# A change to a kernel

A Trainium2 kernel in raw Bass. Each change is traced through the code before it is run; then its result is given, and at the end why.

## The inputs

From the reference program:

~~~python
D_MODEL = 1024
BATCH = 1
SEQ = 1024
DEPTH = 2
DEC_BATCH = 8
DEC_SEQ = 1
PAST_LEN = 1024
PAGE_SIZE = 128
N_MIXERS = 2
N_CONV_LAYERS = (DEPTH + 1) // 2
N_ATTN_LAYERS = DEPTH // 2
CONV_WIDTH = 31
N_HEADS = 16
N_KV_HEADS = 4
HEAD_DIM = D_MODEL // N_HEADS
GROUP = N_HEADS // N_KV_HEADS
ROT_DIM = HEAD_DIM // 4
ROPE_THETA = 500000.0
WINDOW = 128
BLOCK = 128
D_FF = 11 * D_MODEL // 4
FFN_CONV_WIDTH = 3
EPS = 1e-6
kernel_name = "hybrid_conformer_conv_swa_sink_convffn_step"
_drawn_inputs = setup_inputs
def setup_inputs(seed: int = 0) -> dict:
    key = jax.random.key(seed)
    ks = jax.random.split(key, 26)
    def nrm(k, shape, scale=1.0):
        return jax.random.normal(k, shape, jnp.float32) * scale
    buf = min(WINDOW, PAST_LEN)
    qkv_w = (N_HEADS + 2 * N_KV_HEADS) * HEAD_DIM
    return {
        "x_prompt": nrm(ks[0], (BATCH, SEQ, D_MODEL)),
        "x_sample": nrm(ks[1], (DEC_BATCH, DEC_SEQ, D_MODEL)),
        "state_conv": nrm(ks[2], (N_CONV_LAYERS, DEC_BATCH, CONV_WIDTH - 1, D_MODEL), 0.5),
        "cache_k": nrm(ks[3], (N_ATTN_LAYERS, DEC_BATCH, buf, N_KV_HEADS, HEAD_DIM)),
        "cache_v": nrm(ks[4], (N_ATTN_LAYERS, DEC_BATCH, buf, N_KV_HEADS, HEAD_DIM)),
        "state_ffn": nrm(ks[5], (DEPTH, DEC_BATCH, FFN_CONV_WIDTH - 1, D_FF)),
        "norm_mix": 1.0 + nrm(ks[6], (DEPTH, D_MODEL), 0.01),
        "norm_ffn": 1.0 + nrm(ks[7], (DEPTH, D_MODEL), 0.01),
        "norm_final": 1.0 + nrm(ks[8], (D_MODEL,), 0.01),
        "conv_w_pw1": nrm(ks[9], (N_CONV_LAYERS, D_MODEL, 2 * D_MODEL), D_MODEL ** -0.5),
        "conv_b_pw1": nrm(ks[10], (N_CONV_LAYERS, 2 * D_MODEL), 0.01),
        "conv_w_dw": nrm(ks[11], (N_CONV_LAYERS, CONV_WIDTH, D_MODEL), CONV_WIDTH ** -0.5),
        "conv_b_dw": nrm(ks[12], (N_CONV_LAYERS, D_MODEL), 0.01),
        "conv_ln_g": 1.0 + nrm(ks[13], (N_CONV_LAYERS, D_MODEL), 0.01),
        "conv_ln_b": nrm(ks[14], (N_CONV_LAYERS, D_MODEL), 0.01),
        "conv_w_pw2": nrm(ks[15], (N_CONV_LAYERS, D_MODEL, D_MODEL), D_MODEL ** -0.5),
        "conv_b_pw2": nrm(ks[16], (N_CONV_LAYERS, D_MODEL), 0.01),
        "attn_w_qkv": nrm(ks[17], (N_ATTN_LAYERS, D_MODEL, qkv_w), D_MODEL ** -0.5),
        "attn_sinks": nrm(ks[18], (N_ATTN_LAYERS, N_HEADS), 0.5),
        "attn_w_o": nrm(ks[19], (N_ATTN_LAYERS, N_HEADS * HEAD_DIM, D_MODEL), (N_HEADS * HEAD_DIM) ** -0.5),
        "ffn_w_in": nrm(ks[20], (DEPTH, D_MODEL, 2 * D_FF), D_MODEL ** -0.5),
        "ffn_w_dw": nrm(ks[21], (DEPTH, FFN_CONV_WIDTH, D_FF), FFN_CONV_WIDTH ** -0.5),
        "ffn_b_dw": nrm(ks[22], (DEPTH, D_FF), 0.01),
        "ffn_w_down": nrm(ks[23], (DEPTH, D_FF, D_MODEL), D_FF ** -0.5),
    }
def setup_inputs(seed=0):
    import zlib
    import numpy as np
    out = dict(_drawn_inputs(seed))
    spreads = {}
    factors = {'norm_mix': 4.711,
     'norm_ffn': 5.08,
     'norm_final': 34.863,
     'conv_b_pw1': 5.357,
     'conv_b_dw': 4.128,
     'conv_ln_g': 7.02,
     'conv_ln_b': 8.0,
     'conv_b_pw2': 4.699,
     'attn_sinks': 64.0,
     'ffn_b_dw': 8.0}
    for name, (base, spread) in spreads.items():
        noise = np.random.default_rng([zlib.crc32(name.encode()), seed]).standard_normal(out[name].shape)
        drawn = base * np.exp(spread * noise) if base else spread * noise
        out[name] = __import__('jax').numpy.asarray(drawn.astype(out[name].dtype))
    for name, factor in factors.items():
        out[name] = (out[name] * factor).astype(out[name].dtype)
    return out
~~~

## The kernel

This version passes the check below. Parts that the changes do not touch are left out, as marked.

~~~python
from contextlib import ExitStack, contextmanager
import numpy as np
import concourse.bass as bass
from concourse import mybir
F32 = mybir.dt.float32
F32R = mybir.dt.float32r
ALU = mybir.AluOpType
ACT = mybir.ActivationFunctionType
AX = mybir.AxisListType.X
P = 128
D = 1024
KT = D // P
# ... lines 13 to 17 left out
BANK = 512
NB = SEQ // P
F = 2816
FT = F // P
CW = 31
HIST = CW - 1
NPH = 4
PCH = P // NPH
TPP = T // NPH
SPP = SEQ // NPH
# ... lines 28 to 32 left out
HT = T // 2
QC = HT // 2
KP = KT // 2
ND = 2
NU = 7
FA = FT - ND
UA = NU * FA
NPAIR = FA // 2
NG = NPAIR // 2
NSET = 2 * NG
UB = NU * NSET
UL = UA + UB + KT
LSETS = FA + NSET
MM_BEFORE = [28, 60]
ORDER = [(0, 0), (1, 0), (1, 1), (0, 1)] + [(i, x) for i in range(2, 7) for x in range(2)]
PLACE = {ix: r for r, ix in enumerate(ORDER)}
# ... lines 49 to 51 left out
HD = 64
GROUP = 4
# ... lines 54 to 91 left out
class Count:
# ... lines 93 to 100 left out
    def at(self, back=0):
        assert self.n - back > 0, "no wait is for less than one signal"
# ... lines 103 to 116 left out
def build(nc, a):
    ctx = ExitStack()
    with ctx:
        def sb(name, shape, dt=F32, stack=ctx):
            return stack.enter_context(nc.sbuf_tensor(name, shape, dt))
        def sem(name):
            return ctx.enter_context(nc.semaphore(name))
# ... lines 124 to 128 left out
        X = sb("X", [P, KT, T])
        XD = nc.dram_tensor("x_spill", (P, KT, T), F32, kind="Internal").ap()
        MD = nc.dram_tensor("mid_spill", (NPAIR, 7, P, HT), F32, kind="Internal").ap()
        MDF = nc.dram_tensor("first_mid_spill", (ND, P, T), F32, kind="Internal").ap()
        with ExitStack() as s:
            WF = sb("WF", [P, 2, 2, D], F32, s)
# ... lines 135 to 138 left out
        FPAR = sb("FPAR", [P, 2 * NFR, FT])
# ... lines 140 to 145 left out
        with ExitStack() as s:
            sb("skip_tiles_0_1", [P, 2, WKP], F32, s)
            GS = sb("GS", [P, 2, WKP], F32R, s)
# ... lines 149 to 159 left out
        GKEEP = sb("GKEEP", [P, 2, FT, 2 + NS])
# ... lines 161 to 183 left out
        with ExitStack() as s:
            H = sb("H", [P, 2, KT, T], F32R, s)
# ... lines 186 to 193 left out
        PS = ctx.enter_context(nc.psum_tensor("PS", [P, 8, BANK], F32))
# ... lines 195 to 226 left out
        def quad(l, e, i):
            n = l * LSETS + e
# ... lines 229 to 233 left out
        def down_quad(l, v):
            q = (0, 2, 1, 3)[v % 4]
            sets = (l + 1) * LSETS // (1 if q < 3 else 2)
# ... lines 237 to 251 left out
        BY_DVE = [(g, i, j) for g in range(NG) for i in range(7) for j in range(2) if i not in BY_POOL.get(g, ())]
        BY_POOL_IN_ORDER = [(g, i, j) for g in BY_POOL for i in BY_POOL[g] for j in range(2)]
        EVEN, T13, T2M = X[:, 6, 0:T], X[:, 7, 0:T], WK[:, 3, BANK:BANK + HT]
# ... lines 255 to 262 left out
        def tile(t, m, lo=0, hi=T):
            if isinstance(m, int):
                return t[:, m, lo:hi]
            return t[:, bass.ds(m, 1), lo:hi].rearrange("p a b -> p (a b)")
# ... lines 267 to 322 left out
        s_m0 = sem("first_tile_summed")
        s_m0r = sem("first_tile_mean_ready")
        s_d = sem("conv_shifted")
        s_sqc = sem("conv_squared")
        s_cs = sem("conv_summed")
        s_ln = sem("layer_norm_sums_done")
        s_mu = sem("mean_ready")
        s_var = sem("variance_ready")
        s_cg = sem("upper_tiles_centred")
        s_conv = sem("conv_done")
        s_g = sem("gate_rows")
        s_t2 = sem("last_tap")
        s_gc = sem("gate_conv")
        s_silu = sem("silu_ready")
# ... lines 337 to 343 stand in the diff
        s_fl = [sem(f"first_mid_loaded{t}") for t in range(ND)]
        s_mh = sem("operand_hi")
        s_mid = sem("operand_split")
        s_mip = sem("operand_split_by_pool")
        s_bd = sem("block_product_done")
        s_br = sem("block_product_added")
        s_q = [sem(f"raw_quarter_loaded{q}") for q in range(5)]
        s_us = sem("weight_sum_ready")
        s_uh = sem("weight_unit_hi")
        s_ul = sem("weight_unit_ready")
        s_ud = sem("product_done")
        s_p1 = sem("first_product_copied")
        s_p5 = sem("fifth_product_copied")
        s_p6 = sem("sixth_product_copied")
# ... lines 358 to 367 left out
        s_kvh = sem("kv_hi")
        s_kv = sem("kv_ready")
# ... lines 370 to 379 left out
        s_pt = sem("probs_turned")
        s_pth = sem("probs_hi")
# ... lines 382 to 436 left out
        def _(sp):
            ready = Count()
            n = [0]
            def load(src_halves, slot):
# ... lines 441 to 443 left out
                for h, src in enumerate(src_halves):
                    dst = RAW[h * HD:(h + 1) * HD, slot, :]
                    dst = dst.rearrange("p (k n) -> p k n", k=src.shape[-2])
                    sp.dma_start(dst, src).then_inc(s_raw[slot], 16)
# ... lines 448 to 451 left out
            def quarter(signal, q, src):
                for h in range(2):
                    dst = raw_quad(q)[h * HD:(h + 1) * HD, 0:src.shape[1] * P].rearrange("p (k n) -> p k n", k=src.shape[1])
                    sp.dma_start(dst, src[h * HD:(h + 1) * HD]).then_inc(signal, 16)
            def set_quarter(l, e, i):
                q, _ = quad(l, e, i)
                if e < FA:
                    col = (ND + e) * P + (F if i >= 2 else 0)
                    quarter(s_q[q], q, w_quads[l][i % 2, :, :, col:col + P])
                elif e < LSETS:
                    g, h = (e - FA) // 2, (e - FA) % 2
                    f0, c0 = ND + 4 * g + i % 2, (4 * h + 2 * (i // 2)) * P
                    for hp in range(2):
                        rows = slice(hp * HD, (hp + 1) * HD)
                        dst = raw_quad(q)[rows].rearrange("p (j n) -> p j n", j=2)
                        sp.dma_start(dst, w_dn[l][rows, f0:f0 + 3:2, c0:c0 + 2 * P]).then_inc(s_q[q], 16)
                else:
                    down_quarter(l, (0, 2, 1, 3)[i])
            def down_quarter(l, v):
                q, _ = down_quad(l, v)
                quarter(s_q[q], q, w_dn[l][:, 0:ND, v * P:(v + 1) * P])
            def store_mid(l, f):
                sp.wait_ge(s_m, l * FT + f + 1)
# ... lines 475 to 490 stand in the diff
                    sp.dma_start(first_mid(t, 1, True), MDF[t]).then_inc(s_fl[t], 16)
            def gate_rows_out(l):
                sp.wait_ge(s_gkt, 3 * (l + 1))
                sp.dma_start(a["new_ffn_prompt"][l, 0], GROWS[0:2, 0:F]).then_inc(s_gks, 16)
                sp.dma_start(a["new_ffn_sample"][l, :, 1, :], GROWS[2:2 + NS, 0:F]).then_inc(s_gks, 16)
            MM = WK[:, 6, 0:T]
            def ffn(l):
                for f in range(ND):
                    load(halves(w_in[l], f * P), 0)
                    load(halves(w_in[l], f * P + F), 1)
                sp.wait_ge(s_w, ready.at(1))
                set_quarter(l, 0, 0)
                set_quarter(l, 0, 1)
                store_mid(l, 0)
                sp.wait_ge(s_w, ready.at())
                set_quarter(l, 0, 2)
                set_quarter(l, 0, 3)
                sp.wait_ge(s_sum, 2 if l == 0 else 4)
                set_quarter(l, 1, 3)
                sp.dma_start(XD[:, 6:8, :], X[:, 6:8, :]).then_inc(s_xst, 16)
# ... lines 511 to 526 stand in the diff
                        set_quarter(l, e + 1, 0)
                        set_quarter(l, e + 1, 2)
                        sp.wait_ge(s_us, sums + 4)
                        sp.wait_ge(s_ul, units + 4)
                        set_quarter(l, e + 1, 1)
                    else:
                        sp.wait_ge(s_us, sums + 3)
                        sp.wait_ge(s_ul, units + 2)
                        set_quarter(l, e + 1, 0)
                        set_quarter(l, e + 1, 2)
                        sp.wait_ge(s_us, sums + 4)
                        sp.wait_ge(s_ul, units + 1)
                        set_quarter(l, e + 1, 1)
# ... lines 540 to 545 stand in the diff
                    if e == FA - 1:
                        sp.wait_ge(s_ud, (l + 1) * UA - 2)
# ... lines 548 to 559 stand in the diff
                if l == 0:
                    sp.wait_ge(s_bd, 14 * NSET)
                    sp.dma_start(WK[:, 7:9, 0:T], a["const_rope"].rearrange("p (a n) -> p a n", a=2)).then_inc(s_tab, 16)
                sp.wait_ge(s_ul, (l + 1) * UL)
            def relay_in(i):
                sp.wait_ge(s_gs, i + 1)
                for g in range(NGR):
                    if i > 0:
                        sp.wait_ge(s_td, NGR * (i - 1) + g + 1)
                    for r in range(NPH):
                        dst = PB[r * PCH:(r + 1) * PCH, :, g, PAD:PAD + SPP].bitcast(F32)
                        src = GS[g * PCH:(g + 1) * PCH, :, (NPH - 1 - r) * SPP:(NPH - r) * SPP].bitcast(F32)
                        sp.dma_start(dst, src).then_inc(s_in[g], 16)
            def last_rows_out():
# ... lines 574 to 580 left out
            def stacked(base, src, signal):
                done, count = 0, src.shape[0]
                while done < count:
                    row = base + done
                    n = min(count - done, P - row % P)
                    sp.dma_start(FROWS[row % P:row % P + n, row // P, :], src[done:done + n]).then_inc(signal, 16)
# ... lines 587 to 603 left out
            for l in range(2):
                b = l * NFR
                stacked((b + FR_W) * FT, a["ffn_w_dw"][l].rearrange("k (f p) -> (k f) p", p=P), s_late)
                stacked((b + FR_B) * FT, a["ffn_b_dw"][l:l + 1].rearrange("k (f p) -> (k f) p", p=P), s_late)
                stacked((b + FR_ST) * FT, a["state_ffn"][l].rearrange("b k (f p) -> (b k f) p", p=P), s_late)
# ... lines 609 to 612 left out
            sp.dma_start(XD, X[:, :, :]).then_inc(s_spill, 16)
            load(halves(w_pw1, P), 1)
            for i in range(KT):
# ... lines 616 to 619 left out
                elif i + 2 == KT:
# ... lines 621 to 623 left out
            sp.dma_start(X[:, :, :], XD).then_inc(s_back, 16)
# ... lines 625 to 649 left out
            for c, old in ((0, "cache_k"), (2, "cache_v")):
                src = a[old][0].rearrange("b (q w) j d -> (b q) (w j d)", q=16)
                sp.dma_start(WK[:, c:c + 2, 0:D], src.rearrange("p (a n) -> p a n", a=2)).then_inc(s_cache, 16)
# ... lines 653 to 679 left out
        def _(pool):
            started, ready, hi = Count(), Count(), Count()
# ... lines 682 to 688 left out
            def halve(slot):
                pool.sem_inc(s_go, 1)
                nc.gpsimd.tensor_copy(W[:, slot, 0, :], RAW[:, slot, :]).then_inc(s_hi, hi.up())
                pool.wait_ge(s_hi, hi.at())
                nc.gpsimd.tensor_tensor(W[:, slot, 1, :], RAW[:, slot, :],
                                                  W[:, slot, 0, :].bitcast(F32), ALU.subtract).then_inc(s_w, ready.up())
            def stretch(count, per=32):
                with turns(pool, 0, count // 2, {started: 2, ready: 2, hi: 2, raw[0]: per, raw[1]: per}):
                    split(0, per, True)
                    split(1, per, True)
            def ffn_units(l):
# ... lines 700 to 703 left out
                for f in range(ND, FT):
# ... lines 705 to 707 left out
                    if f + 1 < FT:
                        units_head(l, f + 1)
                for s in range(NSET):
# ... lines 711 to 713 left out
            def minus_hi(l, e, i, src):
                n = NU * e + i
                pool.wait_ge(s_uh, l * UL + n + 1)
                nc.gpsimd.tensor_tensor(unit(1, n), src, unit(0, n).bitcast(F32), ALU.subtract).then_inc(s_ul, 1)
            def units_head(l, f):
# ... lines 719 to 721 left out
                pool.wait_ge(s_us, 4 * (l * LSETS + e) + 2)
# ... lines 723 to 726 left out
                n = NU * e
                minus_hi(l, e, 3, raw_quad(quad(l, e, 1)[0]))
                minus_hi(l, e, 4, unit(1, n + 4, WF))
                minus_hi(l, e, 5, unit(1, n + 5, WF))
                minus_hi(l, e, 6, raw_quad(quad(l, e, 3)[0]))
            def operand_lo(l, g, i):
                for j in range(2):
                    pool.wait_ge(s_mh, l * (14 * NG + ND) + 14 * g + 2 * i + j + 1)
                    nc.gpsimd.tensor_tensor(operand(g, i, j, 1), operand(g, i, j, 1, True),
                                            operand(g, i, j, 0).bitcast(F32), ALU.subtract).then_inc(s_mip, 1)
            def block_units(l, s):
                e = FA + s
                n = NU * e
                minus_hi(l, e, 0, raw_quad(quad(l, e, 1)[0]))
# ... lines 741 to 756 stand in the diff
                q, landed = down_quad(l, v)
                pool.wait_ge(s_q[q], landed)
                if v < 4:
                    pool.wait_ge(s_bd, 14 * ((l + 1) * NSET - 1) + 2 * ((5, 6, 3, 4)[v] + 1))
                else:
                    pool.wait_ge(s_mm, MM_BEFORE[l] + v - 3)
                nc.gpsimd.tensor_copy(unit(0, v)[:, 0:n], raw_quad(q)[:, 0:n]).then_inc(s_uh, 1)
                pool.wait_ge(s_uh, l * UL + u + 1)
                nc.gpsimd.tensor_tensor(unit(1, v)[:, 0:n], raw_quad(q)[:, 0:n], unit(0, v)[:, 0:n].bitcast(F32),
                                        ALU.subtract).then_inc(s_ul, 1)
            def after_units(l):
                pool.wait_ge(s_mm, MM_BEFORE[l] + KT - 2)
                split(0, 32, True)
                pool.wait_ge(s_mm, MM_BEFORE[l] + KT)
# ... lines 771 to 813 left out
        def attention_dve(dve, finish_last_tile, heads_lo):
# ... lines 815 to 947 left out
            for p in range(2):
                for hf in range(2):
                    rows, h0 = slice(hf * HD, (hf + 1) * HD), (2 * p + hf) * GROUP
                    src = PS[rows, 5, p * P:(p + 1) * P].rearrange("p (b h) -> p h b", b=NS)[:, h0:h0 + GROUP, :]
                    last = v.tensor_copy(QA[rows, p, :, SEQ:T], src)
# ... lines 953 to 956 left out
        def _(dve):
# ... lines 958 to 994 left out
            def x_add(m, s, bias=None):
                dve.wait_ge(s_mm, mm.next())
                x = chunks(tile(X, m))
# ... lines 998 to 1001 left out
            def residual(side_of, bias, wide, row):
# ... lines 1003 to 1017 left out
                if row is not None:
                    for m in range(FIRST):
                        split_lo(m, X[:, m, :], par(m, row))
                one(KT - 1)
                if row is not None:
                    for m in range(FIRST, KT):
                        split_lo(m, X[:, m, :], par(m, row))
# ... lines 1025 to 1033 left out
            v.tensor_copy(X[:, :, SEQ:T], PS[:, 0, GAINS:GAINS + NS * KT].rearrange("p (n m) -> p m n", n=NS)).then_inc(s_trr, trr.up())
            dve.wait_ge(s_trr, trr.at())
            def first_samples():
                xs = PBLK[:, NS - 1, 0:KT // 2, :].rearrange("p a (b n) -> p (a b) n", n=NS)
                v.tensor_tensor(xs, X[:, :, SEQ:T], PAR[:, R_MIX, :].unsqueeze(2).broadcast_to((P, KT, NS)), ALU.mult).then_inc(s_v, own.up())
# ... lines 1039 to 1042 left out
            for u, (half, m) in enumerate(XUNITS):
                dve.wait_ge(s_hh, hh.next())
                lo = v.scalar_tensor_tensor(x_half(H[:, 1], u), X_PS(u), par(m, R_MIX), x_half(H[:, 0], u).bitcast(F32),
                                            ALU.mult, ALU.subtract)
                if half == 0:
                    lo.then_inc(s_xlo, 1)
                else:
                    lo.then_inc(s_h, h.up())
                if u % 2 == 0:
                    v.tensor_copy(x_half(X, u), X_PS(u)).then_inc(s_xc[0], 1)
# ... lines 1053 to 1106 left out
            def ffn_parameters():
# ... lines 1108 to 1110 left out
                v.tensor_copy(flat[:, 4 * P:2 * NFR * FT], PS[:, 7, 0:2 * NFR * FT - 4 * P]).then_inc(s_trr, trr.up())
# ... lines 1112 to 1221 left out
            GB, TT, MM = WK[:, 4, :], WK[:, 5, 0:T], WK[:, 6, 0:T]
            FIRST_HALF, SECOND_HALF = slice(0, HT), slice(HT, T)
            def ffn(l):
# ... lines 1225 to 1243 left out
                def value(f):
# ... lines 1245 to 1249 left out
                    v.tensor_tensor(chunks(MM), side(1), chunks(TT), ALU.mult).then_inc(s_pr, pr.up())
                    dve.wait_ge(s_pr, pr.at())
                    v.tensor_tensor(MM, MM, RS, ALU.mult).then_inc(s_m, m_.up())
                def operand_sums(j):
# ... lines 1254 to 1256 left out
                    v.tensor_tensor(T1F[:, j, :], X[:, e, second], X[:, e, first], ALU.subtract).then_inc(s_ts, ts.up())
                    dve.wait_ge(s_ta, ta.next())
                    v.scalar_tensor_tensor(T3F[:, j, :], X[:, o, second], go, T2F[:, j, :], ALU.mult, ALU.subtract).then_inc(s_ts, ts.up())
                    dve.wait_ge(s_ts, ts.at())
                    v.scalar_tensor_tensor(T2F[:, j, :], X[:, e, first], ge, T3F[:, j, :], ALU.mult, ALU.add).then_inc(s_ts, ts.up())
# ... lines 1262 to 1267 left out
                def last_operand_sum(j):
# ... lines 1269 to 1275 left out
                    v.scalar_tensor_tensor(out, X[:, o, 0:HT], par(o, R_FFN + l), out, ALU.mult, ALU.subtract).then_inc(s_ts, ts.up())
# ... lines 1277 to 1280 left out
                def taps(f, lo, hi):
                    t = TT[:, lo:hi]
                    dve.wait_ge(s_t2, t2.next())
                    v.scalar_tensor_tensor(t, GB[:, 1 + lo:1 + hi], fpar(f, base + FR_W + 1), t, ALU.mult, ALU.add).then_inc(s_v, own.up())
                    dve.wait_ge(s_v, own.at())
                    return v.scalar_tensor_tensor(t, GB[:, lo:hi], fpar(f, base + FR_W), t, ALU.mult, ALU.add)
                def first_half(f):
                    n, done = l * FA + f - ND, l * UA + NU * (f - ND)
# ... lines 1289 to 1297 left out
                def upper_half(f):
                    n, done = l * FA + f - ND, l * UA + NU * (f - ND)
# ... lines 1300 to 1302 left out
                def second_half(f):
                    n, done = l * FA + f - ND, l * UA + NU * (f - ND)
# ... lines 1305 to 1309 left out
                    v.tensor_tensor(pair_of(GB[:, 2 + HT:2 + T]), vv, pair_of(RS[:, HT:T]), ALU.mult).then_inc(s_gf, 1)
                    dve.wait_ge(s_gf, 2 * n + 2)
                    taps(f, HT, SEQ).then_inc(s_v, own.up())
                    sample_taps(f)
                def values(f):
                    n, done = l * FA + f - ND, l * UA + NU * (f - ND)
                    out = EVEN if f % 2 == 0 else MM
                    z, y = product(z_slot(f)), product(Y_SLOT)
                    dve.wait_ge(s_silu, silu.next())
                    dve.wait_ge(s_ud, done + 7)
                    v.tensor_tensor(z, z, pair_of(TT[:, 0:HT]), ALU.mult).then_inc(s_v, own.up())
                    dve.wait_ge(s_v, own.at())
                    if f == ND:
                        dve.wait_ge(s_xst, 16 * (l + 1))
# ... lines 1324 to 1330 stand in the diff
                    v.tensor_tensor(y, y, pair_of(TT[:, HT:T]), ALU.mult).then_inc(s_v, own.up())
                    dve.wait_ge(s_v, own.at())
                    v.tensor_tensor(pair_of(out[:, HT:T]), y, pair_of(RS[:, HT:T]), ALU.mult).then_inc(s_m, m_.up())
                    if f % 2 == 0:
                        dve.wait_ge(s_m, m_.at())
                        dve.wait_ge(s_zr, n + 1)
                        v.tensor_tensor(T13[:, 0:HT], EVEN[:, HT:T], EVEN[:, 0:HT], ALU.subtract).then_inc(s_v, own.up())
# ... lines 1338 to 1343 stand in the diff
                    v.tensor_tensor(EVEN[:, HT:T], MM[:, 0:HT], T2M, ALU.subtract).then_inc(s_tt, 1)
                def raw_of(e, i):
                    q, landed = quad(l, e, i)
                    dve.wait_ge(s_q[q], landed)
                    return raw_quad(q)
                def first_weight_sums(f):
                    n, before = NU * (f - ND), 4 * (l * LSETS + f - ND)
                    a11, a21, a22 = raw_of(f - ND, 0), raw_of(f - ND, 2), raw_of(f - ND, 3)
                    if f == ND:
                        dve.wait_ge(s_mm, MM_BEFORE[l] - 1)
                    else:
                        dve.wait_ge(s_ud, l * UA + n + 1 - 3)
                    v.tensor_tensor(unit(1, n + 1, WF), a21, a22, ALU.add).then_inc(s_us, 1)
                    dve.wait_ge(s_us, before + 1)
# ... lines 1358 to 1360 left out
                def last_weight_sums(f):
                    n, before = NU * (f - ND), 4 * (l * LSETS + f - ND)
# ... lines 1363 to 1368 left out
                def first_block_sums(s):
                    e = FA + s
                    n, before = NU * e, 4 * (l * LSETS + e)
# ... lines 1372 to 1374 left out
                    else:
                        dve.wait_ge(s_bd, 14 * (l * NSET + s - 1) + 12)
# ... lines 1377 to 1380 left out
                def third_block_sum(s):
                    e = FA + s
                    a11, a21 = raw_of(e, 0), raw_of(e, 2)
                    dve.wait_ge(s_bd, 14 * (l * NSET + s) + 3)
                    v.tensor_tensor(unit(1, NU * e + 5, WF), a11, a21, ALU.subtract).then_inc(s_us, 1)
                def fourth_block_sum(s):
                    e = FA + s
                    a12 = raw_of(e, 1)
                    dve.wait_ge(s_bd, 14 * (l * NSET + s) + 4)
                    dve.wait_ge(s_us, 4 * (l * LSETS + e) + 2)
                    v.tensor_tensor(unit(1, NU * e + 4, WF), a12, S2W, ALU.subtract).then_inc(s_us, 1)
                def operand_lo(g, i, j):
                    dve.wait_ge(s_mh, l * (14 * NG + ND) + 14 * g + 2 * i + j + 1)
                    v.tensor_tensor(operand(g, i, j, 1), operand(g, i, j, 1, True), operand(g, i, j, 0).bitcast(F32),
                                    ALU.subtract).then_inc(s_mid, 1)
                def first_mid_lo(t):
                    dve.wait_ge(s_mh, l * (14 * NG + ND) + 14 * NG + t + 1)
                    v.tensor_tensor(first_mid(t, 1), first_mid(t, 1, True), first_mid(t, 0).bitcast(F32), ALU.subtract).then_inc(s_mid, 1)
                def add_product(s, r):
# ... lines 1400 to 1403 left out
                    before = 14 * (l * NSET + s)
                    if s == 1 and r == 0:
                        dve.wait_ge(s_xld, 16 * (l + 1))
                    dve.wait_ge(s_bd, before + r + 1)
                    other = {(0, 1): (1, 1), (1, 0): (0, 0), (4, 0): (3, 0), (4, 1): (3, 1), (5, 0): (2, 0), (5, 1): (2, 1)}.get((i, x))
                    if other is not None:
                        dve.wait_ge(s_br, before + PLACE[other] + 1)
                    xs = pair_of(X[:, m, half])
                    v.tensor_tensor(xs, product(slot), xs, ALU.add).then_inc(s_br, 1)
                los = iter(BY_DVE)
                def next_lo():
                    for g, i, j in los:
                        operand_lo(g, i, j)
                        return
                def block_set(s):
                    for r in range(14):
                        add_product(s, r)
                        if r == 2:
                            third_block_sum(s)
                        elif r == 3:
                            fourth_block_sum(s)
                        elif r == 11:
                            if s + 1 < NSET:
# ... lines 1427 to 1433 stand in the diff
                sums.n += 1
                operand_sums(0)
                token_scale()
                operand_sums(1)
                token_broadcast()
                if l == 0:
                    dve.wait_ge(s_cks, 16 * 2)
                v.memset(GB[:, 0:2], 0.0).then_inc(s_v, own.up())
                dve.wait_ge(s_v, own.at())
                gate(0, 0)
                operand_sums(2)
                value(0)
                operand_sums(3)
                gate(0, 1)
                first_weight_sums(ND)
                value(1)
                for j in range(KP):
# ... lines 1451 to 1456 stand in the diff
                    first_half(f)
                    upper_half(f)
                    if f + 1 < FT:
                        first_weight_sums(f + 1)
                    else:
                        for _ in range(4):
                            next_lo()
                    second_half(f)
# ... lines 1465 to 1472 stand in the diff
                residual(lambda o: o, None, True, R_MIX + 1 if l == 0 else None)
            ffn(0)
            heads, swapped = Count(), Count()
            v.memset(SW, 0.0).then_inc(s_sz, 1)
            norm_scale()
            dve.wait_ge(s_gks, 16 * 2)
            for j in range(2):
                dve.wait_ge(s_mm, mm.next())
                v.tensor_tensor(chunks(WK[:, 4 + j, 0:T]), side(j), chunks(RS), ALU.mult).then_inc(s_pr, pr.up())
            dve.wait_ge(s_tab, 16)
            v.tensor_tensor(COS, COS, RS, ALU.mult).then_inc(s_v, own.up())
            dve.wait_ge(s_v, own.at())
            v.tensor_tensor(SIN, SIN, RS, ALU.mult).then_inc(s_v, own.up())
# ... lines 1486 to 1497 left out
            def turned_heads(t):
# ... lines 1499 to 1510 left out
                for o in range(2):
                    src = slice(o * HD, (o + 1) * HD)
                    v.tensor_tensor(QA[rows, j // 2, 2 * (q % 2) + o, :], T1[src, :], R[src, :], ALU.add).then_inc(s_heads, heads.up())
# ... lines 1514 to 1535 left out
        def _(act):
# ... lines 1537 to 1540 left out
            for row, src in gains:
                src = src.rearrange("a (m p) -> (a m) p", p=P)
                act.dma_start(ROWS[row * KT:row * KT + src.shape[0], 0, :], src).then_inc(s_rows, 16)
# ... lines 1544 to 1550 left out
            def square(src, dst, reader_back=1):
                act.wait_ge(s_acc, acc.at(reader_back))
                acc.n += 1
                F_(dst, src, ACT.Square).then_inc(s_sq, sq.up())
# ... lines 1555 to 1559 left out
            def residual(row, gain=None, freed=None, halfway=None):
# ... lines 1561 to 1563 left out
                with turns(act, 0, KT // 2 - 1, {pr: 2, acc: 2, sq: 2}) as i:
                    for o in range(2):
                        act.wait_ge(s_pr, pr.next())
                        square(tile(X, i * 2 + o), SQ[o])
# ... lines 1568 to 1571 left out
                def first_sides(lo, hi):
                    for m in range(lo, hi):
                        F_(H[:, 0, m, :], X[:, m, :], ACT.Identity, scale=par(m, row)).then_inc(s_hh, hh.up())
# ... lines 1575 to 1577 left out
                square(X[:, KT - 2, :], SQ[0])
# ... lines 1579 to 1589 left out
                square(X[:, KT - 1, :], SQ[1])
                if gain is not None:
                    gained(KT - 1, gain)
            def gained(m, row):
                F_(tile(X, m), tile(X, m), ACT.Identity, scale=par(m, row)).then_inc(s_xg, 1)
# ... lines 1595 to 1597 left out
            def x_copy(u):
# ... lines 1599 to 1602 left out
                F_(x_half(X, u), X_PS(u), ACT.Copy).then_inc(s_xc[1], 1)
# ... lines 1604 to 1616 left out
            for m in range(KT):
                if m >= 2:
                    act.wait_ge(s_acc, max(1, m - 2))
                F_(SQ[m % 2], X[:, m, :], ACT.Square).then_inc(s_sq, sq.up())
# ... lines 1621 to 1703 left out
            GB, TT = WK[:, 4, :], WK[:, 5, 0:T]
            def ffn(l):
# ... lines 1706 to 1712 left out
                def operand_sums(j):
                    e = 2 * j
                    ge = par(e, R_FFN + l)
                    F_(T2F[:, j, :], X[:, e, HT:T], ACT.Identity, scale=ge).then_inc(s_ta, 1)
# ... lines 1717 to 1725 left out
                def unit_hi(f, i):
                    n = NU * (f - ND) + i
                    if i in (0, 3, 6):
                        q, landed = quad(l, f - ND, {0: 0, 3: 1, 6: 3}[i])
                        act.wait_ge(s_q[q], landed)
                        src = raw_quad(q)
                        if n < 2:
                            act.wait_ge(s_mm, MM_BEFORE[l] - 1)
                        elif n < 4:
# ... lines 1735 to 1737 left out
                    else:
                        act.wait_ge(s_us, 4 * (l * LSETS + f - ND) + {1: 1, 2: 2, 4: 3, 5: 4}[i])
                        src = S2W if i == 2 else unit(1, n, WF)
# ... lines 1741 to 1745 left out
                    F_(unit(0, n), src, ACT.Copy).then_inc(s_uh, 1)
                def gate_half(f, lo, hi):
                    act.wait_ge(s_gf, 2 * l * FA + gt.next())
                    if hi == T:
                        F_(GKEEP[:, l, f, :], GB[:, SEQ:2 + T], ACT.Copy)
                    F_(TT[:, lo:hi], GB[:, 2 + lo:2 + hi], ACT.Identity, scale=fpar(f, base + FR_W + 2),
                       bias=fpar(f, base + FR_B)).then_inc(s_t2, t2.up())
                def silu_half(lo, hi):
                    act.wait_ge(s_gc, gc.next())
                    F_(TT[:, lo:hi], TT[:, lo:hi], ACT.Silu).then_inc(s_silu, silu.up())
                def copied(f, i, dst, slot, signal):
                    act.wait_ge(s_ud, l * UA + NU * (f - ND) + i + 1)
                    F_(pair_of(dst), product(slot), ACT.Copy).then_inc(signal, 1)
                def block_hi(s, i):
                    e = FA + s
# ... lines 1761 to 1763 left out
                    else:
                        at = 14 * (l * NSET + s - (1 if i < 4 else 0))
                        u = i + 3 if i < 4 else i - 4
                        act.wait_ge(s_bd, at + max(PLACE[u, 0], PLACE[u, 1]) + 1)
                    if i in (0, 1, 6):
                        q, landed = quad(l, e, {0: 1, 1: 0, 6: 3}[i])
                        act.wait_ge(s_q[q], landed)
                        src = raw_quad(q)
                    else:
                        act.wait_ge(s_us, 4 * (l * LSETS + e) + {2: 1, 3: 2, 4: 4, 5: 3}[i])
                        src = S2W if i == 3 else unit(1, n, WF)
                    F_(unit(0, n), src, ACT.Copy).then_inc(s_uh, 1)
                def operand_hi(g, i):
                    act.wait_ge(s_ml[i], 32 * (l * NG + g + 1))
                    for j in range(2):
                        F_(operand(g, i, j, 0), operand(g, i, j, 1, True), ACT.Copy).then_inc(s_mh, mh.up())
                def first_mid_hi(t):
                    act.wait_ge(s_fl[t], 16 * (l + 1))
                    F_(first_mid(t, 0), first_mid(t, 1, True), ACT.Copy).then_inc(s_mh, mh.up())
                def block_set(s):
                    g, h = s // 2, s % 2
                    if s == 0:
# ... lines 1786 to 1816 stand in the diff
                roots()
                operand_sums(1)
                gate(0)
                operand_sums(2)
                pr.n += 1
                operand_sums(3)
                gate(1)
                pr.n += 1
                unit_hi(ND, 0)
                unit_hi(ND, 1)
                unit_hi(ND, 2)
                for f in range(ND, FT):
                    unit_hi(f, 3)
                    copied(f, 0, S1P, z_slot(f), s_p1)
# ... lines 1831 to 1842 left out
                    if f + 1 < FT:
# ... lines 1844 to 1847 left out
                    if f + 1 == FT:
                        operand_hi(0, 0)
                    silu_half(0, HT)
                    if f + 1 < FT:
                        unit_hi(f + 1, 1)
                        unit_hi(f + 1, 2)
                    else:
                        block_hi(0, 1)
                        operand_hi(0, 1)
                        operand_hi(0, 2)
                    gate_half(f, HT, T)
                    silu_half(HT, T)
                if l == 0:
                    state_copies()
                for s in range(NSET):
                    block_set(s)
                take_gate_rows(l, 0)
                take_gate_rows(l, 1)
                if l == 0:
                    residual(R_MIX + 1, halfway=lambda: take_gate_rows(l, 2))
                else:
                    residual(None, R_FIN, halfway=lambda: take_gate_rows(l, 2))
# ... lines 1870 to 1876 stand in the diff
            ffn(0)
            roots()
            half_rot = ROT // 2
            kvh = Count()
            F_(IDR[:, :], IDENT, ACT.Copy).then_inc(s_kvh, kvh.up())
            act.wait_ge(s_sz, 1)
            for t in range(KT + 2):
                act.wait_ge(s_pr, pr.n + 3 + t)
                if t > 0:
                    act.wait_ge(s_heads, t if t <= 2 else 2 * t - 2)
                for o in range(2):
                    for to, src in ((o * HD, o * HD + half_rot), (o * HD + half_rot, o * HD)):
                        act.dma_start(SW[to:to + half_rot], WK[src:src + half_rot, 1 + t % 2, 0:T]).then_inc(s_swap, 16)
            qh = Count()
# ... lines 1891 to 1919 left out
            for u, (n, p, b) in enumerate(UNITS):
                act.wait_ge(s_pt, pt.next())
# ... lines 1922 to 1957 left out
        def attention_pe(pe, transpose, PASSES, pr):
# ... lines 1959 to 2000 left out
            def turn(n, p, b):
# ... lines 2002 to 2008 left out
                last.then_inc(s_pt, pt.up())
# ... lines 2010 to 2071 left out
        def _(pe):
# ... lines 2073 to 2119 left out
            def products(l, f):
                n, first = l * FA + f - ND, f == ND
# ... lines 2122 to 2139 left out
                elif f == ND + 1:
# ... lines 2141 to 2151 left out
                if not first:
                    pe.wait_ge(s_m, l * FT + f)
# ... lines 2154 to 2160 left out
            def split_done(l, g, i, j):
                if i in BY_POOL.get(g, ()):
# ... lines 2163 to 2165 left out
            def block_products(l, s):
                g, before = s // 2, 14 * (l * NSET + s)
                for r, (i, x) in enumerate(ORDER):
# ... lines 2169 to 2171 left out
                    if i in BEFORE_ON_BANKS:
                        pe.wait_ge(s_br, before + PLACE[BEFORE_ON_BANKS[i], x] + 1)
                    elif s > 0:
                        pe.wait_ge(s_br, before - 14 + PLACE[4 if i == 0 else 6, x] + 1)
                    elif i == 0 and x == 0:
                        pe.wait_ge(s_gf, 2 * (l + 1) * FA)
                    elif i == 0:
                        pe.wait_ge(s_m, (l + 1) * FT)
                    else:
                        pe.wait_ge(s_zr, (l + 1) * FA - 1 + x)
# ... lines 2182 to 2190 left out
                    last.then_inc(s_bd, 1)
            def down(l, m):
                u, side = UA + UB + m, m % 2
                pe.wait_ge(s_ul, l * UL + u + 1)
                if m == 0:
                    assert mm.n == MM_BEFORE[l]
                    pe.wait_ge(s_br, 14 * NSET * (l + 1) - 1)
# ... lines 2198 to 2273 left out
            def ffn_rows():
                pe.wait_ge(s_late, 16 * s_late_dmas[0])
                pe.wait_ge(s_coef, 2)
                for t in range(7):
                    n = min(P, 2 * NFR * FT - t * P)
# ... lines 2279 to 2366 left out
            def column_sums(bank, src, first, last):
                for b in range(NB + 1):
                    n = P if b < NB else NS
                    mm_ = matmul(PS[0:n, bank, b:b + 1], src[:, b * P:b * P + n], ONES[:, 0:1], start=first and b == 0, stop=last,
                                 skip_group_check=True)
                return mm_
            def mean_sums(src, first, last):
                for c in range(NCH):
                    mm_ = matmul(PS[:, c, 0:CH], ONES, src[:, c * CH:(c + 1) * CH], start=first, stop=last,
# ... lines 2376 to 2398 left out
            def gate_rows(l, part):
                if part > 0:
                    pe.wait_ge(s_gkt, 3 * l + part)
                for j, f in enumerate(range(8 * part, min(8 * part + 8, FT))):
                    last = transpose(PS[0:2 + NS, 6 + j // 4, (j % 4) * P:(j % 4 + 1) * P], GKEEP[:, l, f, :])
                last.then_inc(s_gk, 1)
            def ffn(l):
# ... lines 2406 to 2409 left out
                for f in range(ND, FT):
                    products(l, f)
                for s in range(NSET):
                    block_products(l, s)
                for m in range(KT):
                    down(l, m)
                    if m == 0:
                        pe.wait_ge(s_br, 14 * NSET * (l + 1))
# ... lines 2418 to 2458 left out
            for b in range(NB):
# ... lines 2460 to 2463 left out
                elif b >= 4:
                    pe.wait_ge(s_ya, b // 2 - 1)
                for m in range(KT):
                    last = transpose(Y_PS(b)[:, m * P:(m + 1) * P], X[:, m, b * P:(b + 1) * P])
                last.then_inc(s_tr, tr.up())
            pe.wait_ge(s_trr, trr.next())
            for m in range(KT):
                last = transpose(PS[0:NS, m // 4, (m % 4) * P:(m % 4 + 1) * P], X[:, m, SEQ:T])
# ... lines 2472 to 2494 left out
~~~

## The check

Each version is built for the chip and then run in the instruction-level simulator with its race detector on. The run must end, and the outputs must be finite and agree with the reference within bounds. A version can fail by a data race, a semaphore race, a deadlock, NaN or inf, wrong values, a read of memory that it has not written, or a refusal by the build. The simulator fills memory that was never written with NaN and refuses most reads of bytes that still belong to an earlier tile. The race detector takes semaphore waits and drains, with what follows from them, as order. Queue order serves between TensorE's matmuls and transposes, except in the row-tile case below; on another engine it does not order a compute instruction's write after an earlier compute instruction's read, whatever the distance. It also counts as data races, when nothing orders them, two engines on one PSUM bank and 32-partition quadrant, reads included; two matmuls from different row tiles of one tiling mode into one bank and quadrant; and two Pool instructions in which different Q7 cores both read or both write the same 16 partitions, the cores being counted from each operand's start partition. A wait on an engine's compute instruction covers its earlier compute instructions. Most reads of SBUF or PSUM bytes last written under another tensor's name are refused, padding included.

## Change 1, to the kernel above

~~~diff
--- before.py
+++ after.py
@@ -337,7 +337,9 @@
         s_m = sem("mid_ready")
         s_md = sem("first_mids_stored")
         s_tt = sem("pair_sums_ready")
-        s_ps = sem("pair_stored")
+        s_pe = sem("pair_even_stored")
+        s_pts = sem("pair_sums_stored")
+        s_ps = sem("pair_odd_stored")
         s_xst = sem("last_x_tiles_stored")
         s_xld = sem("last_x_tiles_back")
         s_ml = [sem(f"operand_loaded{i}") for i in range(7)]
@@ -475,16 +477,18 @@
                 sp.dma_start(MDF[f], MM).then_inc(s_md, 16)
             def store_pair(l, j):
                 sp.wait_ge(s_tt, l * NPAIR + j + 1)
-                for at, src in ((0, MM), (2, T13), (4, EVEN)):
+                for at, src, signal in ((4, EVEN, s_pe), (2, T13, s_pts), (0, MM, s_ps)):
                     sp.dma_start(MD[j, at:at + 2].rearrange("o p n -> p o n"),
-                                 src.rearrange("p (o n) -> p o n", o=2)).then_inc(s_ps, 16)
+                                 src.rearrange("p (o n) -> p o n", o=2)).then_inc(signal, 16)
                 sp.dma_start(MD[j, 6], T2M).then_inc(s_ps, 16)
             def load_operands(l, g, which):
                 for i in which:
                     if l * NG + g > 0:
                         sp.wait_ge(s_ml[i], 32 * (l * NG + g))
                     for j in range(2):
-                        sp.wait_ge(s_ps, 64 * (l * NPAIR + 2 * g + j + 1))
+                        sp.wait_ge(s_pe, 16 * (l * NPAIR + 2 * g + j + 1))
+                        sp.wait_ge(s_pts, 16 * (l * NPAIR + 2 * g + j + 1))
+                        sp.wait_ge(s_ps, 32 * (l * NPAIR + 2 * g + j + 1))
                         sp.dma_start(operand(g, i, j, 1, True), MD[2 * g + j, STORED_AT[i]]).then_inc(s_ml[i], 16)
             def load_first_mids(l):
                 for t in range(ND):
@@ -511,16 +515,6 @@
                 store_mid(l, 1)
                 for e in range(LSETS):
                     sums, units, blocks = 4 * (l * LSETS + e), l * UL + NU * e, 14 * (l * NSET + e - FA)
-                    if e == FA:
-                        load_operands(l, 1, range(3))
-                    if e == FA + 1:
-                        load_operands(l, 1, range(3, 7))
-                    if e > FA + 1 and e % 2 == 0:
-                        sp.wait_ge(s_bd, blocks)
-                        if e == LSETS - 2:
-                            load_first_mids(l)
-                        else:
-                            load_operands(l, (e - FA) // 2 + 1, range(7))
                     if e < FA:
                         sp.wait_ge(s_us, sums + 3)
                         sp.wait_ge(s_ul, units + 1)
@@ -540,6 +534,25 @@
                     if e == FA - 1:
                         sp.wait_ge(s_ud, (l + 1) * UA - 4)
                         load_operands(l, 0, range(4))
+                    if 0 < e <= FA and e % 2 == 0:
+                        store_pair(l, e // 2 - 1)
+                    if e == FA:
+                        sp.wait_ge(s_pe, 16 * NPAIR * (l + 1))
+                        sp.wait_ge(s_pts, 16 * NPAIR * (l + 1))
+                        sp.dma_start(X[:, 6:8, :], XD[:, 6:8, :]).then_inc(s_xld, 16)
+                        load_operands(l, 1, range(4))
+                    elif e > FA:
+                        g, h = (e - FA) // 2, (e - FA) % 2
+                        if e == LSETS - 2:
+                            load_first_mids(l)
+                        elif h == 0:
+                            load_operands(l, g + 1, range(4, 7))
+                        elif e == FA + 1:
+                            load_operands(l, 1, range(4, 7))
+                        if h == 1 and g + 2 < NG:
+                            for i in range(4):
+                                sp.wait_ge(s_bd, blocks + max(PLACE[i, 0], PLACE[i, 1]) + 1)
+                                load_operands(l, g + 2, (i,))
                     if e + 2 <= LSETS:
                         sp.wait_ge(s_ul, units + NU)
                         set_quarter(l, e + 2, 3)
@@ -548,12 +561,6 @@
                         load_operands(l, 0, range(4, 6))
                         sp.wait_ge(s_ud, (l + 1) * UA)
                         load_operands(l, 0, range(6, 7))
-                    elif e < FA and e % 2 == 1:
-                        store_pair(l, e // 2)
-                    if e == FA:
-                        store_pair(l, NPAIR - 1)
-                        sp.wait_ge(s_ps, 64 * NPAIR * (l + 1))
-                        sp.dma_start(X[:, 6:8, :], XD[:, 6:8, :]).then_inc(s_xld, 16)
                 for v in range(4, KT):
                     sp.wait_ge(s_ul, l * UL + UA + UB + v - 3)
                     down_quarter(l, v)
@@ -741,16 +748,19 @@
                 minus_hi(l, e, 1, raw_quad(quad(l, e, 0)[0]))
                 if s == 0:
                     operand_lo(l, 0, 2)
+                if s == 2:
+                    operand_lo(l, 1, 5)
+                    operand_lo(l, 1, 6)
                 pool.wait_ge(s_us, 4 * (l * LSETS + e) + 2)
                 minus_hi(l, e, 2, unit(1, n + 2, WF))
                 minus_hi(l, e, 3, S2W)
                 minus_hi(l, e, 4, unit(1, n + 4, WF))
                 minus_hi(l, e, 5, unit(1, n + 5, WF))
-                if s < 2:
-                    operand_lo(l, s, 5)
+                if s == 0:
+                    operand_lo(l, 0, 5)
                 minus_hi(l, e, 6, raw_quad(quad(l, e, 3)[0]))
-                if s < 2:
-                    operand_lo(l, s, 6)
+                if s == 0:
+                    operand_lo(l, 0, 6)
             def down_unit(l, v):
                 n = ND * P
                 u = UA + UB + v
@@ -1324,7 +1334,11 @@
                     if f == ND + 1:
                         dve.wait_ge(s_md, 16 * ND * (l + 1))
                     if n >= 2:
-                        dve.wait_ge(s_ps, 64 * (n // 2))
+                        if f % 2 == 0:
+                            dve.wait_ge(s_pe, 16 * (n // 2))
+                            dve.wait_ge(s_pts, 16 * (n // 2))
+                        else:
+                            dve.wait_ge(s_ps, 32 * (n // 2))
                     v.tensor_tensor(pair_of(out[:, 0:HT]), z, pair_of(RS[:, 0:HT]), ALU.mult).then_inc(s_zr, 1)
                     dve.wait_ge(s_silu, silu.next())
                     dve.wait_ge(s_c22, n + 1)
@@ -1338,6 +1352,8 @@
                 def pair_sums(f):
                     dve.wait_ge(s_m, l * FT + f + 1)
                     dve.wait_ge(s_v, own.at())
+                    if l * FA + f - ND >= 2:
+                        dve.wait_ge(s_ps, 32 * ((l * FA + f - ND) // 2))
                     v.tensor_tensor(T13[:, HT:T], MM[:, HT:T], EVEN[:, HT:T], ALU.subtract).then_inc(s_v, own.up())
                     v.tensor_tensor(T2M, MM[:, HT:T], T13[:, 0:HT], ALU.subtract).then_inc(s_v, own.up())
                     dve.wait_ge(s_v, own.at())
@@ -1427,7 +1443,7 @@
                                 first_block_sums(s + 1)
                         elif s == 0 and r == 7:
                             pair_sums(FT - 1)
-                        elif s + 1 < NSET and r in {0: (0, 1, 4, 5, 12, 13), 1: (4, 5, 6, 7, 8, 9, 10, 12)}.get(s, range(4, 11)):
+                        elif s + 1 < NSET and r in {0: (0, 1, 4, 5), 2: (0, 1, 4, 5, 6, 7, 8, 9, 10, 12)}.get(s, (5, 6, 7, 8, 9, 10) if s > 1 and s % 2 else (4, 5, 6, 7, 8, 9, 10, 12)):
                             next_lo()
                         elif s + 1 == NSET and r in (5, 8):
                             first_mid_lo(0 if r == 5 else 1)
@@ -1451,6 +1467,8 @@
                     last_operand_sum(j)
                 for f in range(ND, FT):
                     last_weight_sums(f)
+                    if f % 2 == 0 and f > ND:
+                        pair_sums(f - 1)
                     if f == ND:
                         for j in range(KP):
                             last_operand_lo(j)
@@ -1465,8 +1483,6 @@
                     if f + 1 == FT:
                         first_block_sums(0)
                     values(f)
-                    if f % 2 == 1 and f + 1 < FT:
-                        pair_sums(f)
                 for s in range(NSET):
                     block_set(s)
                 assert next(los, None) is None
@@ -1786,31 +1802,28 @@
                         operand_hi(0, 3)
                         block_hi(0, 2)
                     block_hi(s, 3)
-                    if s == 0:
-                        operand_hi(0, 4)
+                    early, late = {0: ((4,), (5,)), 1: ((0, 1), (2, 3)), 2: ((4, 5, 6), ())}.get(
+                        s, ((4, 5, 6), ()) if h else ((0, 1), (2, 3)))
+                    if s + 2 < NSET:
+                        for i in early:
+                            operand_hi(0 if s == 0 else 1 if s < 3 else g + 1, i)
                     block_hi(s, 4)
                     block_hi(s, 5)
-                    if s == 0:
-                        operand_hi(0, 5)
+                    if s + 2 < NSET:
+                        for i in late:
+                            operand_hi(0 if s == 0 else 1 if s < 3 else g + 1, i)
+                        if s == 2:
+                            for i in range(4):
+                                operand_hi(2, i)
+                    elif s + 1 == NSET:
+                        first_mid_hi(0)
+                        first_mid_hi(1)
                     block_hi(s, 6)
                     if s == 0:
                         operand_hi(0, 6)
-                    elif s + 1 == NSET:
-                        first_mid_hi(0)
-                        first_mid_hi(1)
-                    elif s + 2 < NSET:
-                        lo, hi = {1: (1, 7)}.get(s, ((0, 4), (4, 7))[h])
-                        operand_hi(g + 1, lo)
                     if s + 1 < NSET:
                         block_hi(s + 1, 0)
-                        if s == 0:
-                            operand_hi(1, 0)
-                        elif s + 2 < NSET:
-                            operand_hi(g + 1, lo + 1)
                         block_hi(s + 1, 1)
-                        if 0 < s and s + 2 < NSET:
-                            for i in range(lo + 2, hi):
-                                operand_hi(g + 1, i)
                         block_hi(s + 1, 2)
                 gt.n = 0
                 operand_sums(0)
@@ -1870,7 +1883,7 @@
             def take_gate_rows(l, part):
                 act.wait_ge(s_gk, 3 * l + part + 1)
                 if part == 0:
-                    act.wait_ge(s_ps, 64 * NPAIR * (l + 1))
+                    act.wait_ge(s_ps, 32 * NPAIR * (l + 1))
                 n = min(8 * P, F - part * 8 * P)
                 F_(GROWS[0:2 + NS, part * 8 * P:part * 8 * P + n],
                    PS[0:2 + NS, 6:8, :].rearrange("p a n -> p (a n)")[:, 0:n], ACT.Copy).then_inc(s_gkt, 1)
~~~

### Trace

1. Hunks in order.
   - Semaphores: `s_ps` splits into `s_pe`, `s_pts` and `s_ps`.
   - `store_pair`: EVEN signals `s_pe`, T13 `s_pts`, MM and T2M `s_ps` (32 per pair). `load_operands` waits on all three.
   - SP loop: `load_operands` calls move and are regrouped, the explicit `s_bd` wait goes, `store_pair` moves to even `e`, and the X reload waits only on `s_pe` and `s_pts`.
   - Pool: `operand_lo` for g=1, i=5,6 moves from s=1 to s=2.
   - DVE `values` and `pair_sums` get the split waits. The `next_lo` slots change, and `pair_sums(f - 1)` moves to the top of even f.
   - ACT `block_set` reorders `operand_hi` and `first_mid_hi`.
   - `take_gate_rows` waits for 32 per pair.

2. Constants: FA=20, NPAIR=10, NG=5, NSET=10, LSETS=30. PLACE gives i=0 max 3, i=1 max 2, i=2 max 5, i=3 max 7.

3. Does every writer of a stored buffer wait for its store?
   - Even f writes EVEN and T13's lower half after `s_pe` and `s_pts` reach 16*(n//2). At f=4, n=2, that is 16, pair 0's store.
   - Odd f writes MM after `s_ps` 32*(n//2). At f=5, n=3, that is 32.
   - T2M is written in `pair_sums(5)` after `dve.wait_ge(s_ps, 32 * ...)`.
   - The upper halves of T13 and EVEN follow the even waits in DVE program order.
   - At l=1, f=2, n=20, the wait is 160, all ten pairs.
   
   All four sources are covered.

4. Can another pair's increment satisfy one of these waits? The two `s_ps` DMAs of pair k+1 need `s_tt` from a `pair_sums` that has already waited for 32*(k+1). The `s_pe` and `s_pts` DMAs of pair k+1 follow `values`, which waited for the full count. Increments of two pairs never mix.

5. Does the moved `pair_sums` deadlock? SP at e=2 loads quarters of set 3, then `store_pair(0)` waits for `s_tt` 1. DVE gives it at f=4, after `last_weight_sums(4)`. The quarters for that were loaded at e=0 (quarter 3) and e=1 (0, 2, 1). Next, `first_weight_sums(5)` needs quarters 0 and 2 from e=2, issued before the store, and quarter 3 from e=1. `values(4)` then needs `s_pe` 16, already issued. At e=18, pair 8 comes from DVE at f=20 the same way. At e=20, pair 9 comes from r=7 of block set 0, which needs only group 0's operands. No cycle appears.

6. Are values intact between `values(3)` and the later `pair_sums(3)`? EVEN stays until `values(4)` and MM until `values(5)`, both after `pair_sums(3)`, whose reads are covered by the `dve.wait_ge(s_v, own.at())` in `values(4)` ahead of its write of EVEN. The `s_m` wait covers both odd halves, and `own.at()` covers T13's lower half. Nothing printed writes them in between; the body of `last_weight_sums` is partly left out.

7. X reload: it overwrites tiles 6 and 7, which are EVEN and T13. Both stores are awaited, and `s_tt` 10 covers DVE's reads. MM and T2M lie in WK, so `s_ps` is not needed there. But did `s_xld` also protect later MM writes in layer 1? Now SP does not wait for MM's last store before the reload. `load_operands(l, 4, ...)` waits for `s_ps` 320; its `s_ml` feeds ACT, then `s_mh`, then DVE. That gives the order by waits. `take_gate_rows` still waits explicitly for MM and T2M.

8. Removed `sp.wait_ge(s_bd, blocks)`. At e=22 it kept group 2 off group 0's slots until 28 products were done. Now i=4..6 load after `s_us` reaches sums+3, the signal of `third_block_sum(2)`, itself behind `s_bd` 28+3. The earlier loads of i=0..3, at e=21, wait for 14 + PLACE + 1: 18, 17, 20 and 22. Each is the last use of that operand in s=1. At e=28, `load_first_mids` likewise follows 112+3.

9. Group 1's i=3 now loads at e=20 instead of e=21. The operand addresses are left out. The load is behind `s_ud` (l+1)*UA at e=19 and behind `s_tt` at r=7, so every weight-product read is over. Nothing printed shows another owner.

10. ACT order of `operand_hi`, counted by `s_mh` as 14*g+2*i+j+1: s=0 ends g0 with 4,5,6. s=1 gives g1 0..3. s=2 gives g1 4..6, then g2 0..3. s=3 gives g2 4..6, s=4 g3 0..3, s=5 g3 4..6, s=6 g4 0..3, s=7 g4 4..6. s=8 has none, and s=9 has the first mids. The order is exactly increasing, so no index names the wrong copy.

11. DVE counts. BY_POOL's definition is left out; Pool's printed calls indicate 2,5,6 for g0 and 5,6 for g1. That leaves DVE 8 + 10 + 3*14 = 60 items. Calls: 4 before the sets, then 4, 8, 10, 6, 8, 6, 8, 6 for s=0..7. The sum is 60, and s=8 finds the iterator empty, so the `assert` holds.

12. Waits inside the sets.
    - At s=2, r=0 DVE wants `s_mh` for (1,4). ACT gives it after `block_hi(2, 3)`, which needs set 1's products and the first two sums from r=11 of s=1. SP loaded it at e=21.
    - At r=4 DVE wants (2,0). ACT is past `block_hi(2, 5)` once r=2 and r=3 have signalled. PE needs (1,4) only at r=8.
    - At s=1, r=8 DVE wants (1,2), after `block_hi(1, 5)`, again behind r=2,3.
    - At s=3, r=5 it wants (2,4), loaded at e=22.
    
    None waits on its own successor.

13. Pool at s=2 stalls before unit 2 for (1,5) and (1,6). ACT makes these before `block_hi(2, 4)`, and `block_hi(2, 3)` needs nothing from Pool's unit 2. Pool has already given units 0 and 1. PE reaches i=5 only at r=10. It closes.

14. SP at e=21 blocks until product 22 before loading set 23's quarter 3. DVE's r=11 in s=1 needs set 22, whose quarter 3 came at e=20 and 0, 2 at e=21 ahead of the block. At s=3, quarter 3 of set 24 came at e=22. The order holds.

15. Data readiness and reuse. MD reads wait for all three semaphores of both pairs, whichever row STORED_AT names. `s_ml[i]` cannot be met by a later group, because SP waits for 32*(l*NG+g) first. ACT's hi write for group g+2 follows that load, hence PE's last read. `first_mid_hi` in s=9 now precedes `block_hi(9, 6)`. Its addresses are left out, but its raw half loads during s=8, when group 3's operands are dead.

16. Weighing: no certain fault was found. The riskiest new access is the early reload of group g+2 over group g, closed by `sp.wait_ge(s_bd, blocks + max(PLACE[i, 0], PLACE[i, 1]) + 1)`. The remaining doubt is in the left-out operand and first-mid addresses. The forecast is that the version passes.

Verdict before the run: it passes the check (chance of passing: 84 in 100).

### Result

The version passed the check. It also gave the right result on a Trainium2 chip.

## Why change 1 passed

A near version failed with a data race:

~~~text
PsumBankConflict: PSUM bank conflict (core 0): DVE READ(PS) and the earlier Activation READ(PS) both use PSUM bank 4, partitions 0-31, and nothing orders them: the earlier instruction is Activation instruction #825 and engine DVE is only synchronized with Activation instructions through #819.
Prior Instruction I-10513 : ACT Activation wait:S[probs_turned]>=1 out=[dt.float32r@PT_set:[[2048, 128], [1, 1024]]] in=[dt.float32@PS_set+2048:[[4096, 128], [1, 1024]], 0, 1, 0] func=ActivationFunctionType.Copy  update:S[probs_hi]++1
[cut]
~~~

From that version to this one:

~~~diff
--- before.py
+++ after.py
@@ -339,5 +339,5 @@
         s_tt = sem("pair_sums_ready")
         s_pe = sem("pair_even_stored")
-        s_pt = sem("pair_sums_stored")
+        s_pts = sem("pair_sums_stored")
         s_ps = sem("pair_odd_stored")
         s_xst = sem("last_x_tiles_stored")
@@ -478,5 +478,5 @@
             def store_pair(l, j):
                 sp.wait_ge(s_tt, l * NPAIR + j + 1)
-                for at, src, signal in ((4, EVEN, s_pe), (2, T13, s_pt), (0, MM, s_ps)):
+                for at, src, signal in ((4, EVEN, s_pe), (2, T13, s_pts), (0, MM, s_ps)):
                     sp.dma_start(MD[j, at:at + 2].rearrange("o p n -> p o n"),
                                  src.rearrange("p (o n) -> p o n", o=2)).then_inc(signal, 16)
@@ -488,5 +488,5 @@
                     for j in range(2):
                         sp.wait_ge(s_pe, 16 * (l * NPAIR + 2 * g + j + 1))
-                        sp.wait_ge(s_pt, 16 * (l * NPAIR + 2 * g + j + 1))
+                        sp.wait_ge(s_pts, 16 * (l * NPAIR + 2 * g + j + 1))
                         sp.wait_ge(s_ps, 32 * (l * NPAIR + 2 * g + j + 1))
                         sp.dma_start(operand(g, i, j, 1, True), MD[2 * g + j, STORED_AT[i]]).then_inc(s_ml[i], 16)
@@ -539,5 +539,5 @@
                     if e == FA:
                         sp.wait_ge(s_pe, 16 * NPAIR * (l + 1))
-                        sp.wait_ge(s_pt, 16 * NPAIR * (l + 1))
+                        sp.wait_ge(s_pts, 16 * NPAIR * (l + 1))
                         sp.dma_start(X[:, 6:8, :], XD[:, 6:8, :]).then_inc(s_xld, 16)
                         load_operands(l, 1, range(4))
@@ -1337,5 +1337,5 @@
                         if f % 2 == 0:
                             dve.wait_ge(s_pe, 16 * (n // 2))
-                            dve.wait_ge(s_pt, 16 * (n // 2))
+                            dve.wait_ge(s_pts, 16 * (n // 2))
                         else:
                             dve.wait_ge(s_ps, 32 * (n // 2))
~~~

The easiest break was the new semaphore's Python name. The kernel already has `s_pt = sem("probs_turned")`, printed below the changed block in `build`. The near version first bound `s_pt = sem("pair_sums_stored")`; the later line rebound it. Its nested engine functions run after both assignments, so every `s_pt` there meant `probs_turned`.

Each T13 store then added 16 to that semaphore: 160 over the ten pairs of `ffn(0)`, before attention. ACT's `act.wait_ge(s_pt, pt.next())`, shown in the message as `wait:S[probs_turned]>=1`, was already met without the PE turn's `last.then_inc(s_pt, pt.up())`. ACT instruction #825 could read PSUM bank 4 too early, beside a DVE read ordered only through #819. The message does not identify that DVE instruction. Two reads of one bank and quadrant count, by the check and by the PSUM page.

Here `s_pts = sem("pair_sums_stored")` is a separate name, used at the store and in all its waits, so `probs_turned` receives only the turns' signals.

The other real risk, loading group g+2 over group g, is held for i=0..3 by `sp.wait_ge(s_bd, blocks + max(PLACE[i, 0], PLACE[i, 1]) + 1)`: 18, 17, 20 and 22 at e=21 of layer 0. For i=4..6 it is held by SP's `s_us` wait for sums+3, as step 8 says. A version without that wait was not run.

The trace in hindsight. Steps 3, 4, 8, 10 and 11 carried the forecast: store waits before each overwrite, the reload waits, ACT's copy order and the 60 DVE items all recount correctly. The gap is an omission: no step compared the new variable names with later assignments in `build`, though `s_pt = sem("probs_turned")` is printed. That is the risk the near version hit.

Steps 9 and 15 rested on left-out `operand` and `first_mid` addresses, step 11 inferred `BY_POOL` from Pool's calls, and step 6 could not see all of `last_weight_sums`. The pass settles these for the simulator. The chip run separately gave the right result.

To carry over. When a change adds a semaphore variable to one large Python builder, search the whole builder for another assignment to that name, later ones included: nested engine functions use the last binding, and a semaphore shared by mistake lets a wait pass early when its count leaves out the other increments.
